# A change to a kernel

A Trainium2 kernel in Tile for eight cores. Each change is traced through the code before it is run; then its result is given, and at the end why.

## The inputs

From the reference program:

~~~python
D_MODEL = 1024
BATCH = 1
SEQ = 1024
DEPTH = 1
N_META = 16
BLOCK = 128
META_PAD = BLOCK - N_META
RET_HEADS = 4
RET_DK = D_MODEL // 8
RET_DV = D_MODEL // 4
DIFF_HEADS = 8
DIFF_HD = D_MODEL // 16
DIFF_VD = 2 * DIFF_HD
CONV_WIDTH = D_MODEL
CONV_K = 3
N_BRANCH = 3
BRANCH_W = D_MODEL
D_FF = 4 * D_MODEL
EPS = 1e-6
NEG_INF = -1e30
IN_WIDTHS = (RET_HEADS * RET_DK, RET_HEADS * RET_DK, RET_HEADS * RET_DV, RET_HEADS * RET_DV,
             2 * DIFF_HEADS * DIFF_HD, 2 * DIFF_HEADS * DIFF_HD, DIFF_HEADS * DIFF_VD,
             CONV_WIDTH, CONV_WIDTH, CONV_WIDTH, N_BRANCH * D_MODEL)
D_IN = sum(IN_WIDTHS)
kernel_name = "hybrid_retention_diffattn_shortconv_block"
_drawn_inputs = setup_float32
def setup_float32(seed: int = 0) -> dict:
    key = jax.random.key(0)
    ks = jax.random.split(key, 13)
    nrm = jax.random.normal
    f32 = jnp.float32
    return {
        "x": nrm(ks[0], (BATCH, SEQ, D_MODEL), f32),
        "meta_tokens": nrm(ks[1], (N_META, D_MODEL), f32),
        "norm1_w": 1.0 + 0.02 * nrm(ks[2], (DEPTH, D_MODEL), f32),
        "w_in": nrm(ks[3], (DEPTH, D_MODEL, D_IN), f32) * D_MODEL ** -0.5,
        "conv_w": nrm(ks[4], (DEPTH, CONV_K, CONV_WIDTH), f32) * CONV_K ** -0.5,
        "diff_lambda": 0.1 * nrm(ks[5], (DEPTH, 4, DIFF_HD), f32),
        "diff_subln_w": 1.0 + 0.02 * nrm(ks[6], (DEPTH, DIFF_VD), f32),
        "w_branch": nrm(ks[7], (DEPTH, N_BRANCH, BRANCH_W, D_MODEL), f32) * BRANCH_W ** -0.5,
        "w_out": nrm(ks[8], (DEPTH, D_MODEL, D_MODEL), f32) * D_MODEL ** -0.5,
        "norm2_w": 1.0 + 0.02 * nrm(ks[9], (DEPTH, D_MODEL), f32),
        "w_up": nrm(ks[10], (DEPTH, D_MODEL, D_FF), f32) * D_MODEL ** -0.5,
        "w_down": nrm(ks[11], (DEPTH, D_FF, D_MODEL), f32) * D_FF ** -0.5,
        "final_norm_w": 1.0 + 0.02 * nrm(ks[12], (D_MODEL,), f32),
    }
def setup_float32(seed=0):
    import zlib
    import numpy as np
    out = dict(_drawn_inputs(seed))
    spreads = {}
    factors = {'diff_subln_w': 7.148, 'norm2_w': 3.545, 'final_norm_w': 2.875}
    for name, (base, spread) in spreads.items():
        noise = np.random.default_rng([zlib.crc32(name.encode()), seed]).standard_normal(out[name].shape)
        drawn = base * np.exp(spread * noise) if base else spread * noise
        out[name] = __import__('jax').numpy.asarray(drawn.astype(out[name].dtype))
    for name, factor in factors.items():
        out[name] = (out[name] * factor).astype(out[name].dtype)
    return out
def setup_inputs():
    return {k: jnp.asarray(v).astype(jnp.bfloat16) for k, v in setup_float32(0).items()}
~~~

## The kernel

This version passes the check below.

~~~python
import contextlib
import numpy as np
import ml_dtypes
import concourse.bass as bass
import concourse.tile as tile
from concourse import mybir
BF = mybir.dt.bfloat16
F32 = mybir.dt.float32
ACT = mybir.ActivationFunctionType
ALU = mybir.AluOpType
AX = mybir.AxisListType
T = 1040
NM = 16
EPS = 1e-6
NB = 8
GRP = [list(range(8))]
def input_shard_spec():
    return {"conv_w": (None, None, ("core_a", "core_b", "hbm"))}
def _consts():
    bf = ml_dtypes.bfloat16
    sq = np.zeros((128, 256), np.float32)
    sq[:, 0:128] = np.eye(128)
    q = np.arange(128)
    sq[:, 128:256] = np.where(q[:, None] >= q[None, :], 0.0, -1e30)
    pos = np.arange(T, dtype=np.float64)
    kaug = np.zeros((8, 2, T), np.float64)
    for h in range(8):
        slope = 2.0 ** (-(h + 1))
        kaug[h, 0] = slope * 32 * (pos // 32)
        kaug[h, 1] = slope * (pos % 32)
    ret = np.zeros((8, 128, 260), np.float32)
    i = np.arange(128, dtype=np.float64)
    for c in range(8):
        h = c // 2
        lg = np.log1p(-np.exp2(-5.0 - h))
        d = i[None, :] - i[:, None]
        ret[c, :, 0:128] = np.where(d >= 0, np.exp(lg * np.maximum(d, 0)), 0.0)
        ret[c, :, 128:256] = np.exp(lg * (i + 1.0))[None, :]
        ret[c, :, 256] = np.exp(lg * (127.0 - i))
        ret[c, :, 257] = np.exp(lg * 128.0)
        ret[c, 0:16, 258] = np.exp(lg * (127.0 - np.arange(112, 128)))
    return sq.astype(bf), kaug.astype(bf), ret
def kernel(tc, ins, outs):
    nc = tc.nc
    out = outs[0]
    x = ins["x"]
    w_in = ins["w_in"]
    sq_np, kaug_np, ret_np = _consts()
    sq_d = nc.inline_tensor(sq_np, name="c_sq")
    kaug_d = nc.inline_tensor(kaug_np, name="c_kaug")
    ret_d = nc.inline_tensor(ret_np, name="c_ret")
    with tc.tile_pool(name="cst", bufs=1) as cst, \
         tc.tile_pool(name="xch", bufs=1) as xch, \
         tc.tile_pool(name="wst2", bufs=1) as wst2, \
         contextlib.ExitStack() as ctx:
        sq = cst.tile([128, 256], BF, name="sq")
        ident = sq[:, 0:128]
        mbias = sq[:, 128:256]
        rows = cst.tile([32, 128], BF, name="rows")
        colw = cst.tile([128, 32], F32, name="colw")
        mhalf = cst.tile([128, 1], F32, name="mhalf")
        ones = cst.tile([128, 128], BF, name="ones")
        gin = xch.tile([128, 8, 3, 128], BF, name="gin")
        din = xch.tile([128, 8, 128], BF, name="din")
        cin = xch.tile([128, 8, 128], BF, name="cin")
        rin = xch.tile([128, 8, 2, 128], BF, name="rin")
        def big():
            return wst2.tile([128, 8, 1024], BF, name="big", tag="big", bufs=5)
        nc.gpsimd.memset(mhalf[:], -0.5)
        nc.gpsimd.memset(ones[:], 1.0 / 256)
        def rstd_of(pool, ms, p, tag):
            r = pool.tile([128, 1], F32, name=tag, tag=tag, bufs=4)
            nc.gpsimd.tensor_tensor(r[0:p], ms, mhalf[0:p, 0:1], ALU.pow)
            return r
        with tc.tile_pool(name="sB", bufs=1, side="right") as sB, \
             tc.tile_pool(name="ps", bufs=1, space=bass.MemoryType.PSUM) as ps, \
             tc.collective(replica_groups=GRP, shared_outs=[gin[:], din[:], cin[:], rin[:]], sems=4) as cc:
            sem_g, sem_d, sem_c, sem_r = cc.sems
            poolA = tc.tile_pool(name="sA", bufs=1, side="left")
            s1 = poolA.__enter__()
            def proj_ps():
                return ps.tile([128, 512], F32, name="pj", tag="pj", bufs=2)
            def tr_ps(tag="trp"):
                return ps.tile([128, 1024], BF, name="trp", tag=tag, bufs=2)
            def xtile(name):
                return s1.tile([128, T], BF, name=name, tag="xt", bufs=5)
            def xtileB(name):
                return sB.tile([128, T], BF, name=name, tag="xtb", bufs=4)
            nc.scalar.dma_start(out=sq[:], in_=sq_d[:, :])
            xt = [xtile("xt") if t < 5 else xtileB("xt") for t in range(9)]
            for t in (1, 2, 0, 3, 4):
                src = ins["meta_tokens"][:, :] if t == 0 else x[0, (t - 1) * 128:t * 128, :]
                nc.sync.dma_start(out=xt[t][0:(NM if t == 0 else 128), 0:1024], in_=src)
            nc.scalar.dma_start(out=rows[0:8, :], in_=ins["norm1_w"][0, :].rearrange("(k p) -> k p", p=128))
            lamt = s1.tile([128, 256], BF, name="lamt", tag="lamt")
            nc.gpsimd.dma_start(out=lamt[:], in_=ins["diff_lambda"][0].rearrange("a b -> (a b)").partition_broadcast(128))
            nc.gpsimd.dma_start(out=rows[8:16, :], in_=ins["norm2_w"][0, :].rearrange("(k p) -> k p", p=128))
            nc.gpsimd.dma_start(out=rows[16:19, :], in_=ins["conv_w"][0, :, :])
            nc.gpsimd.dma_start(out=rows[19:20, :], in_=ins["diff_subln_w"][:, :])
            pid = nc.sync.partition_id()
            off = pid * 128
            hoff = (pid // 2) * 128
            wv = w_in[0].rearrange("(k p) n -> p k n", p=128)
            def wtile(pool, tag, bufs, *cols):
                w = pool.tile([128, 8, sum(c[2] for c in cols)], BF, name="w", tag=tag, bufs=bufs)
                at = 0
                for o, b, sz in cols:
                    nc.sync.dma_start(out=w[:, :, at:at + sz], in_=wv[:, :, bass.ds(o + b, sz)])
                    at += sz
                return w
            kq = [s1.tile([128, T], BF, name=f"kq{m}") for m in range(2)]
            qq = [s1.tile([128, 1024], BF, name=f"qq{m}") for m in range(2)]
            rc = s1.tile([128, 260], F32, name="rc")
            w_dq = wtile(s1, "w", 2, (off, 3072, 128))
            w_dk = wtile(s1, "w", 2, (off, 4096, 128))
            w_v = wtile(s1, "wv", 1, (off, 1024, 128), (off, 5120, 128))
            for t in range(5, 9):
                nc.sync.dma_start(out=xt[t][:, 0:1024], in_=x[0, (t - 1) * 128:t * 128, :])
            for m in range(2):
                nc.gpsimd.memset(qq[m][64:66, :], 1.0)
                nc.sync.dma_start(out=kq[m][64:66, :], in_=kaug_d[bass.ds(pid, 1), :, :].rearrange("a r t -> (a r) t"))
            w_rq = wtile(sB, "wc", 3, (hoff, 0, 128))
            w_rk = wtile(sB, "wc", 3, (hoff, 512, 128))
            nc.sync.dma_start(out=rc[:], in_=ret_d[bass.ds(pid, 1), :, :].rearrange("a p n -> (a p) n"))
            w_rg = wtile(sB, "wc", 3, (off, 2048, 128))
            w_g = wtile(sB, "wg", 1, (pid * 384, 9216, 384))
            wbr = {}
            def load_wbr(b):
                wbr[b] = big()
                nc.sync.dma_start(out=wbr[b][:], in_=ins["w_branch"][0, b].rearrange("(k p) n -> p k n", p=128))
            load_wbr(1)
            load_wbr(0)
            w_cc = wtile(sB, "wc", 3, (off, 7168, 128))
            w_cx = wtile(sB, "wc", 3, (off, 8192, 128))
            load_wbr(2)
            wout = big()
            nc.sync.dma_start(out=wout[:], in_=ins["w_out"][0].rearrange("(k p) n -> p k n", p=128))
            w_cb = wtile(sB, "wc", 3, (off, 6144, 128))
            wupv = ins["w_up"][0].rearrange("(k p) n -> p k n", p=128)
            wdnv = ins["w_down"][0].rearrange("(k p) n -> p k n", p=128)
            wup = [big()]
            nc.sync.dma_start(out=wup[0][:], in_=wupv[:, :, 0:1024])
            cps = tr_ps()
            nc.tensor.transpose(cps[:, 0:8], rows[0:8, :], ident[0:8, 0:8])
            nc.vector.tensor_copy(colw[:, 0:8], cps[:, 0:8])
            n1 = [colw[:, k:k + 1] for k in range(8)]
            cw = [colw[:, 16 + k:17 + k] for k in range(3)]
            sub_w = colw[:, 19:20]
            hT = sB.tile([128, 8, T], BF, name="hT")
            def norm_tile(t):
                p = NM if t == 0 else 128
                junk = s1.tile([128, T], BF, name="junk", tag="P", bufs=4)
                ss = s1.tile([128, 1], F32, name="ss", tag="ss", bufs=4)
                if t % 2 == 1:
                    nc.scalar.activation(junk[0:p, 0:1024], xt[t][0:p, 0:1024], ACT.Square, accum_out=ss[0:p])
                else:
                    nc.vector.scalar_tensor_tensor(junk[0:p, 0:1024], xt[t][0:p, 0:1024], 1.0, xt[t][0:p, 0:1024],
                                                   op0=ALU.mult, op1=ALU.mult, accum_out=ss[0:p])
                nc.vector.tensor_scalar(ss[0:p], ss[0:p], 1.0 / 1024, EPS, op0=ALU.mult, op1=ALU.add)
                rs = rstd_of(s1, ss[0:p], p, "rs")
                nc.vector.tensor_scalar_mul(xt[t][0:p, 0:1024], xt[t][0:p, 0:1024], rs[0:p])
            TR_TAGS = ["trp", "sp", "ov"]
            ntr = [0]
            def trans_tiles(ts, c0):
                n = sum(NM if t == 0 else 128 for t in ts)
                per = 1024 // max(n, 128)
                for k0 in range(0, 8, per):
                    pt = tr_ps(TR_TAGS[ntr[0] % 3])
                    ntr[0] += 1
                    for k in range(k0, k0 + per):
                        for i, t in enumerate(ts):
                            p = NM if t == 0 else 128
                            o = (k - k0) * (1024 // per) + i * 128
                            nc.tensor.transpose(pt[:, o:o + p], xt[t][0:p, k * 128:(k + 1) * 128], ident[0:p, 0:p])
                    for k in range(k0, k0 + per):
                        o = (k - k0) * (1024 // per)
                        if k % 2 == 0:
                            nc.vector.tensor_scalar_mul(hT[:, k, c0:c0 + n], pt[:, o:o + n], n1[k])
                        else:
                            nc.scalar.activation(hT[:, k, c0:c0 + n], pt[:, o:o + n], ACT.Copy, scale=n1[k])
            for t in (1, 2, 0, 3, 4):
                norm_tile(t)
            trans_tiles([1, 2, 3, 4], NM)
            trans_tiles([0], 0)
            for t in range(5, 9):
                norm_tile(t)
            trans_tiles([5, 6, 7, 8], NM + 512)
            META, H0, H1 = (0, NM), (NM, 512), (NM + 512, 512)
            def projT(w, chunks, evac, wo=0):
                for (c0, n) in chunks:
                    pt = proj_ps()
                    for k in range(8):
                        nc.tensor.matmul(pt[:, 0:n], lhsT=w[:, k, wo:wo + 128], rhs=hT[:, k, c0:c0 + n],
                                         start=(k == 0), stop=(k == 7))
                    evac(pt, c0, n)
            def ev_dq(pt, c0, n):
                nc.scalar.mul(qq[0][0:64, c0 - NM:c0 - NM + n], pt[0:64, 0:n], 0.125)
                nc.vector.tensor_scalar_mul(qq[1][0:64, c0 - NM:c0 - NM + n], pt[64:128, 0:n], 0.125)
            def ev_dk(pt, c0, n):
                nc.vector.tensor_copy(kq[0][0:64, c0:c0 + n], pt[0:64, 0:n])
                nc.scalar.copy(kq[1][0:64, c0:c0 + n], pt[64:128, 0:n])
            V = s1.tile([128, 9, 256], BF, name="V")
            def projV(t):
                p = NM if t == 0 else 128
                c0 = 0 if t == 0 else NM + (t - 1) * 128
                pt = proj_ps()
                for k in range(8):
                    nc.tensor.matmul(pt[0:p, 0:256], lhsT=hT[:, k, c0:c0 + p], rhs=w_v[:, k, :], start=(k == 0), stop=(k == 7))
                nc.any.tensor_copy(V[0:p, t, :], pt[0:p, 0:256])
            qT = qdT = kT = kd = None
            qT, qdT, kT, kd = xtile("qT"), xtile("qdT"), xtile("kT"), xtile("kd")
            intraT = rc[:, 0:128]
            qdec = rc[:, 128:256]
            def ev_rq(pt, c0, n):
                a = c0 - NM
                nc.scalar.copy(qT[:, a:a + n], pt[:, 0:n])
                nc.vector.tensor_mul(qdT[:, a:a + n].rearrange("p (c i) -> p c i", i=128),
                                     pt[:, 0:n].rearrange("p (c i) -> p c i", i=128),
                                     qdec.unsqueeze(1).to_broadcast([128, n // 128, 128]))
            def ev_rk(pt, c0, n):
                nc.scalar.mul(kT[:, c0:c0 + n], pt[:, 0:n], 128.0 ** -0.5)
            projT(w_dq, [H0], ev_dq)
            projT(w_dk, [META, H0], ev_dk)
            for t in range(5):
                projV(t)
            projT(w_dq, [H1], ev_dq)
            projT(w_dk, [H1], ev_dk)
            for t in range(5, 9):
                projV(t)
            cps = tr_ps()
            nc.tensor.transpose(cps[:, 0:20], rows[0:20, :], ident[0:20, 0:20])
            nc.vector.tensor_copy(colw[:, 8:20], cps[:, 8:20])
            lamp = s1.tile([128, 2, 64], F32, name="lamp", tag="A", bufs=2)
            lams = s1.tile([128, 4], F32, name="lams")
            lt = lamt[:].rearrange("p (a b c) -> p a b c", a=2, b=2)
            nc.vector.tensor_mul(lamp[:], lt[:, :, 0, :], lt[:, :, 1, :])
            nc.vector.reduce_sum(lams[:, 0:2], lamp[:], axis=AX.X)
            nc.scalar.activation(lams[:, 0:2], lams[:, 0:2], ACT.Exp)
            nc.vector.tensor_sub(lams[:, 2:3], lams[:, 1:2], lams[:, 0:1])
            nc.vector.tensor_scalar_add(lams[:, 2:3], lams[:, 2:3], -0.2)
            nlam = lams[:, 2:3]
            dsend = s1.tile([128, 8, 128], BF, name="dsend", tag="xt", bufs=5)
            bnds = [0, 400, 912, 1040]
            def attn_block(b):
                n = NM + 128 * (b + 1)
                P = []
                s1t = []
                for m in range(2):
                    S = s1.tile([128, T], F32, name="S", tag="S", bufs=2)
                    mx = s1.tile([128, 4], F32, name="mx", tag="mx", bufs=4)
                    nch = 0
                    for ci in range(3):
                        lo, hi = bnds[ci], min(bnds[ci + 1], n)
                        if lo >= n:
                            break
                        nch += 1
                        sp = ps.tile([128, 512], F32, name="sp", tag="sp", bufs=2)
                        last = hi == n
                        nc.tensor.matmul(sp[:, 0:hi - lo], lhsT=qq[m][0:66, b * 128:(b + 1) * 128], rhs=kq[m][0:66, lo:hi],
                                         start=True, stop=not last)
                        if last:
                            nc.tensor.matmul(sp[:, n - 128 - lo:n - lo], lhsT=ident, rhs=mbias, start=False, stop=True)
                        nc.vector.tensor_scalar(S[:, lo:hi], sp[:, 0:hi - lo], 1.0, -3.0e38, op0=ALU.mult, op1=ALU.max,
                                                accum_out=mx[:, ci:ci + 1])
                    nmx = s1.tile([128, 1], F32, name="nmx", tag="nmx", bufs=4)
                    nc.vector.tensor_reduce(nmx[:], mx[:, 0:nch], axis=AX.X, op=ALU.max, negate=True)
                    Pm = s1.tile([128, T], BF, name="P", tag="P", bufs=4)
                    sm = s1.tile([128, 1], F32, name="sm", tag="sm", bufs=6)
                    nc.scalar.activation(Pm[:, 0:n], S[:, 0:n], ACT.Exp, bias=nmx[:], accum_out=sm[:])
                    P.append(Pm)
                    s1t.append(sm)
                cf = s1.tile([128, 4], F32, name="cf", tag="cf", bufs=3)
                nc.vector.reciprocal(cf[:, 0:1], s1t[1][:])
                nc.vector.scalar_tensor_tensor(cf[:, 1:2], s1t[0][:], nlam, cf[:, 0:1], op0=ALU.mult, op1=ALU.mult)
                A = s1.tile([128, T], BF, name="A", tag="A", bufs=2)
                nc.vector.scalar_tensor_tensor(A[:, 0:n], P[1][:, 0:n], cf[:, 1:2], P[0][:, 0:n], op0=ALU.mult, op1=ALU.add)
                AT = s1.tile([128, 9, 128], BF, name="AT", tag="AT", bufs=2)
                pt = tr_ps()
                for kb in range(b + 1):
                    nc.tensor.transpose(pt[:, kb * 128:(kb + 1) * 128], A[:, NM + kb * 128:NM + (kb + 1) * 128], ident)
                ptm = tr_ps()
                nc.tensor.transpose(ptm[0:NM, 0:128], A[:, 0:NM], ident)
                nc.any.tensor_copy(AT[:, 0:b + 1, :].rearrange("p a c -> p (a c)"), pt[:, 0:(b + 1) * 128])
                nc.any.tensor_copy(AT[0:NM, 8, :], ptm[0:NM, 0:128])
                ov = ps.tile([128, 512], F32, name="ov", tag="ov", bufs=2)
                nc.tensor.matmul(ov[:, 0:128], lhsT=AT[0:NM, 8, :], rhs=V[0:NM, 0, 128:256], start=True, stop=False)
                for kb in range(b + 1):
                    nc.tensor.matmul(ov[:, 0:128], lhsT=AT[:, kb, :], rhs=V[:, kb + 1, 128:256], start=False, stop=kb == b)
                oj = s1.tile([128, 128], BF, name="oj", tag="oj", bufs=1)
                nc.scalar.activation(oj[:], ov[:, 0:128], ACT.Square, accum_out=cf[:, 2:3])
                nc.vector.scalar_tensor_tensor(cf[:, 3:4], s1t[0][:], EPS, s1t[0][:], op0=ALU.mult, op1=ALU.mult)
                nc.vector.scalar_tensor_tensor(cf[:, 2:3], cf[:, 2:3], 1.0 / 128, cf[:, 3:4], op0=ALU.mult, op1=ALU.add)
                rs = rstd_of(s1, cf[:, 2:3], 128, "rsd")
                on = s1.tile([128, 128], BF, name="on", tag="on", bufs=2)
                nc.vector.tensor_scalar(on[:], ov[:, 0:128], rs[:], 0.8, op0=ALU.mult, op1=ALU.mult)
                po = tr_ps()
                nc.tensor.transpose(po[:, 0:128], on[:], ident)
                nc.vector.tensor_scalar_mul(dsend[:, b, :], po[:, 0:128], sub_w)
            rsend = s1.tile([128, 8, 2, 128], BF, name="rsend")
            state = [None]
            def kdec(t0, t1):
                pk = tr_ps()
                for t in range(t0, t1):
                    p = NM if t == 0 else 128
                    c0 = 0 if t == 0 else NM + (t - 1) * 128
                    nc.tensor.transpose(pk[0:p, (t - t0) * 128:(t - t0 + 1) * 128], kT[:, c0:c0 + p], ident)
                f0 = t0
                if t0 == 0:
                    nc.vector.tensor_scalar_mul(kd[0:NM, 0:128], pk[0:NM, 0:128], rc[0:NM, 258:259])
                    f0 = 1
                nc.vector.tensor_scalar_mul(kd[:, f0 * 128:t1 * 128], pk[:, (f0 - t0) * 128:(t1 - t0) * 128], rc[:, 256:257])
            def ret_chunk(c):
                pkv = NM if c == 0 else 128
                kv = ps.tile([128, 512], F32, name="ov", tag="ov", bufs=2)
                nc.tensor.matmul(kv[:, 0:128], lhsT=kd[0:pkv, c * 128:(c + 1) * 128], rhs=V[0:pkv, c, 0:128], start=True, stop=True)
                stn = s1.tile([128, 128], F32, name="st", tag="st", bufs=2)
                if c == 0:
                    nc.vector.tensor_copy(stn[:], kv[:, 0:128])
                else:
                    nc.vector.scalar_tensor_tensor(stn[:], state[0][:], rc[:, 257:258], kv[:, 0:128], op0=ALU.mult, op1=ALU.add)
                state[0] = stn
                sb = s1.tile([128, 128], BF, name="sb", tag="sb", bufs=2)
                nc.gpsimd.tensor_copy(sb[:], stn[:])
                sc = ps.tile([128, 512], F32, name="ov", tag="ov", bufs=2)
                nc.tensor.matmul(sc[:, 0:128], lhsT=kT[:, NM + c * 128:NM + (c + 1) * 128], rhs=qT[:, c * 128:(c + 1) * 128],
                                 start=True, stop=True)
                scm = s1.tile([128, 128], BF, name="scm", tag="scm", bufs=2)
                nc.vector.tensor_mul(scm[:], sc[:, 0:128], intraT)
                yp = ps.tile([128, 512], F32, name="ov", tag="ov", bufs=2)
                nc.tensor.matmul(yp[:, 0:128], lhsT=V[:, c + 1, 0:128], rhs=scm[:], start=True, stop=False)
                nc.tensor.matmul(yp[:, 0:128], lhsT=sb[:], rhs=qdT[:, c * 128:(c + 1) * 128], start=False, stop=True)
                nc.any.tensor_copy(rsend[:, c, 0, :], yp[:, 0:128])
            for b in range(2):
                attn_block(b)
            projT(w_rq, [H0], ev_rq)
            projT(w_rk, [META, H0], ev_rk)
            kdec(0, 5)
            for b in range(2, 4):
                attn_block(b)
                ret_chunk(2 * (b - 2))
                ret_chunk(2 * (b - 2) + 1)
            projT(w_rq, [H1], ev_rq)
            projT(w_rk, [H1], ev_rk)
            kdec(5, 8)
            for b in range(4, 6):
                attn_block(b)
                ret_chunk(2 * (b - 2))
                ret_chunk(2 * (b - 2) + 1)
            def ev_rg(pt, c0, n):
                b0 = (c0 - NM) // 128
                th = sB.tile([128, 512], F32, name="th", tag="th", bufs=2)
                nc.scalar.activation(th[:, 0:n], pt[:, 0:n], ACT.Tanh, scale=0.5)
                nc.vector.scalar_tensor_tensor(rsend[:, b0:b0 + 4, 1, :], th[:, 0:n].rearrange("p (s f) -> p s f", s=4), 1.0,
                                               pt[:, 0:n].rearrange("p (s f) -> p s f", s=4), op0=ALU.add, op1=ALU.mult)
            projT(w_rg, [H0, H1], ev_rg)
            cc.remote_dma_broadcast_einops(rin[:].rearrange("p s a f -> p s (a f)"), rsend[:].rearrange("p s a f -> p s (a f)"),
                                           remote_sem=sem_r, rearrange="R p S f -> S p R f")
            for b in range(6, 8):
                attn_block(b)
            cc.remote_dma_broadcast_einops(din[:], dsend[:], remote_sem=sem_d, rearrange="R p S f -> S p R f")
            cc.wait_inc(sem_r, 16, acquire=[rin[:]])
            yc = s1.tile([128, 8, 128], BF, name="yc", tag="xt", bufs=5)
            ysq = s1.tile([128, 8, 128], BF, name="ysq", tag="xt", bufs=5)
            rsl = s1.tile([128, 4], F32, name="rsl")
            rv = rin[:].rearrange("p (h e) a f -> p e a h f", e=2)
            ycv = yc[:].rearrange("p (h e) f -> p e h f", e=2)
            yqv = ysq[:].rearrange("p (h e) f -> p e h f", e=2)
            def v4(t):
                return t[:].rearrange("p (h f) -> p h f", h=4)
            pm = ps.tile([128, 512], F32, name="sp", tag="sp", bufs=2)
            for e in range(2):
                nc.tensor.matmul(pm[:], lhsT=ones[:], rhs=rv[:, e, 0], start=(e == 0), stop=(e == 1))
            for e in range(2):
                nc.vector.tensor_sub(ycv[:, e], rv[:, e, 0], v4(pm))
                nc.scalar.activation(yqv[:, e], ycv[:, e], ACT.Square)
            pv = ps.tile([128, 512], F32, name="sp", tag="sp", bufs=2)
            for h in range(4):
                for e in range(2):
                    nc.tensor.matmul(pv[:, h:h + 1], lhsT=ysq[:, 2 * h + e, :], rhs=ones[:, 0:1], start=(e == 0), stop=(e == 1))
            nc.vector.tensor_scalar(rsl[:, 0:4], pv[:, 0:4], EPS, None, op0=ALU.add)
            nc.gpsimd.tensor_tensor(rsl[:, 0:4], rsl[:, 0:4], mhalf[:].to_broadcast([128, 4]), ALU.pow)
            dg = s1.tile([128, 4, 128], BF, name="dg", tag="xt", bufs=5)
            for h in range(4):
                nc.vector.tensor_scalar_mul(dg[:, h, :], ident, rsl[:, h:h + 1])
            rb = ps.tile([128, 512], F32, name="sp", tag="sp", bufs=2)
            nc.tensor.matmul(rb[:], lhsT=ones[:], rhs=dg[:].rearrange("p h f -> p (h f)"), start=True, stop=True)
            for e in range(2):
                nc.vector.scalar_tensor_tensor(ycv[:, e], ycv[:, e], 128.0, v4(rb), op0=ALU.mult, op1=ALU.mult)
                nc.vector.tensor_mul(rv[:, e, 0], ycv[:, e], rv[:, e, 1])
            poolA.__exit__(None, None, None)
            s2w = ctx.enter_context(tc.tile_pool(name="s2w", bufs=1, side="left", reuse_waits="tile"))
            late = [s2w.tile([128, 8, 1024], BF, name=f"late{i}") for i in range(4)]
            for i in range(2):
                nc.sync.dma_start(out=late[i][:], in_=wupv[:, :, (i + 1) * 1024:(i + 2) * 1024])
            wup += late[0:3]
            gsend = sB.tile([128, 8, 3, 128], BF, name="gsend")
            for gi in range(3):
                def ev_g(pt, c0, n, gi=gi):
                    th = sB.tile([128, 512], F32, name="th", tag="th", bufs=2)
                    nc.scalar.activation(th[:, 0:n], pt[:, 0:n], ACT.Tanh, scale=0.5)
                    b0 = (c0 - NM) // 128
                    nc.vector.tensor_scalar(gsend[:, b0:b0 + 4, gi, :], th[:].rearrange("p (s f) -> p s f", s=4), 0.5, 0.5,
                                            op0=ALU.mult, op1=ALU.add)
                projT(w_g, [H0, H1], ev_g, wo=gi * 128)
            cc.remote_dma_broadcast_einops(gin[:].rearrange("p s a f -> p s (a f)"), gsend[:].rearrange("p s a f -> p s (a f)"),
                                           remote_sem=sem_g, rearrange="R p S f -> S p R f")
            ccs, u, y0, y1 = xtileB("ccs"), xtileB("u"), xtileB("y0"), xtileB("y1")
            csend = sB.tile([128, 8, 128], BF, name="csend", tag="xtb", bufs=4)
            def ev_cc(pt, c0, n):
                nc.scalar.copy(ccs[:, c0:c0 + n], pt[:, 0:n])
            projT(w_cc, [META, H0, H1], ev_cc)
            def ev_cx(pt, c0, n):
                nc.vector.tensor_mul(u[:, c0:c0 + n], pt[:, 0:n], ccs[:, c0:c0 + n])
            projT(w_cx, [META, H0, H1], ev_cx)
            y2 = xtileB("y2")
            nc.vector.tensor_scalar_mul(y0[:, 0:1024], u[:, NM - 2:NM - 2 + 1024], cw[0])
            nc.vector.scalar_tensor_tensor(y1[:, 0:1024], u[:, NM - 1:NM - 1 + 1024], cw[1], y0[:, 0:1024], op0=ALU.mult, op1=ALU.add)
            nc.vector.scalar_tensor_tensor(y2[:, 0:1024], u[:, NM:NM + 1024], cw[2], y1[:, 0:1024], op0=ALU.mult, op1=ALU.add)
            cflat = csend[:].rearrange("p s f -> p (s f)")
            def ev_cb(pt, c0, n):
                nc.vector.tensor_mul(cflat[:, c0 - NM:c0 - NM + n], pt[:, 0:n], y2[:, c0 - NM:c0 - NM + n])
            projT(w_cb, [H0, H1], ev_cb)
            cc.remote_dma_broadcast_einops(cin[:], csend[:], remote_sem=sem_c, rearrange="R p S f -> S p R f")
            for i in (2, 3):
                nc.gpsimd.tensor_copy(late[i][:, 0, 0:1], csend[:, 7, 127:128])
                nc.sync.dma_start(out=late[i][:], in_=wupv[:, :, 3072:4096] if i == 2 else wdnv[:, 0:8, :])
            cc.wait_inc(sem_d, 16, acquire=[din[:]])
            cc.wait_inc(sem_g, 16, acquire=[gin[:]])
            cc.wait_inc(sem_c, 16, acquire=[cin[:]])
        with tc.tile_pool(name="s2", bufs=1, side="right", reuse_waits="tile") as s2, \
             tc.tile_pool(name="ps2", bufs=1, space=bass.MemoryType.PSUM) as ps2:
            xr = s2.tile([128, 1024], BF, name="xr")
            fnw = s2.tile([128, 1024], BF, name="fnw")
            nc.sync.dma_start(out=xr[:], in_=x[0, bass.ds(off, 128), :])
            nc.sync.dma_start(out=fnw[:], in_=ins["final_norm_w"][:].partition_broadcast(128))
            wdn = late[3:]
            for i in range(1, 4):
                w = big()
                nc.sync.dma_start(out=w[:], in_=wdnv[:, i * 8:(i + 1) * 8, :])
                wdn.append(w)
            def pb():
                return ps2.tile([128, 512], F32, name="pb", tag="pb", bufs=4)
            ginf = gin[:].rearrange("p s a f -> p (s a f)")
            acc = s2.tile([128, 1024], F32, name="acc")
            mT = s2.tile([128, 8, 128], BF, name="mT")
            mTf = mT[:].rearrange("p k f -> p (k f)")
            def branch(bi, b, act):
                for jh in range(2):
                    pt = pb()
                    for jj in range(4):
                        j = jh * 4 + jj
                        for k in range(8):
                            nc.tensor.matmul(pt[:, jj * 128:(jj + 1) * 128], lhsT=wbr[b][:, k, j * 128:(j + 1) * 128],
                                             rhs=act[:, k, :], start=(k == 0), stop=(k == 7))
                    sl = slice(jh * 512, (jh + 1) * 512)
                    g = ginf[:, b * 1024 + jh * 512:b * 1024 + (jh + 1) * 512]
                    if bi == 0:
                        nc.vector.tensor_mul(acc[:, sl], pt[:], g)
                    else:
                        tm = s2.tile([128, 512], F32, name="tm", tag="tm", bufs=2)
                        nc.vector.tensor_mul(tm[:], pt[:], g)
                        nc.vector.tensor_add((mTf if bi == 2 else acc)[:, sl], tm[:], acc[:, sl])
            branch(0, 1, din)
            branch(1, 0, rin[:, :, 0])
            branch(2, 2, cin)
            x1 = s2.tile([128, 1024], F32, name="x1")
            h2 = s2.tile([128, 1024], BF, name="h2", tag="h2")
            h2T = s2.tile([128, 8, 128], BF, name="h2T")
            sst = s2.tile([128, 12], F32, name="sst")
            jk = s2.tile([128, 512], BF, name="jk", tag="jk", bufs=2)
            for j in range(2):
                sl = slice(j * 512, (j + 1) * 512)
                pt = pb()
                for k in range(8):
                    nc.tensor.matmul(pt[:], lhsT=mT[:, k, :], rhs=wout[:, k, sl], start=(k == 0), stop=(k == 7))
                nc.vector.tensor_add(h2[:, sl], pt[:], xr[:, sl])
                nc.vector.tensor_add(x1[:, sl], pt[:], xr[:, sl])
                pt2 = ps2.tile([128, 1024], BF, name="pt2", tag="pt2", bufs=2)
                for k in range(4):
                    nc.tensor.transpose(pt2[:, k * 128:(k + 1) * 128], h2[:, j * 512 + k * 128:j * 512 + (k + 1) * 128], ident)
                for k in range(4):
                    kk = j * 4 + k
                    if k % 2 == 0:
                        nc.vector.tensor_scalar_mul(h2T[:, kk, :], pt2[:, k * 128:(k + 1) * 128], colw[:, 8 + kk:9 + kk])
                    else:
                        nc.scalar.activation(h2T[:, kk, :], pt2[:, k * 128:(k + 1) * 128], ACT.Copy, scale=colw[:, 8 + kk:9 + kk])
            for j in range(2):
                nc.scalar.activation(jk[:], x1[:, j * 512:(j + 1) * 512], ACT.Square, accum_out=sst[:, j:j + 1])
            nc.vector.tensor_add(sst[:, 2:3], sst[:, 0:1], sst[:, 1:2])
            nc.vector.tensor_scalar(sst[:, 2:3], sst[:, 2:3], 1.0 / 1024, EPS, op0=ALU.mult, op1=ALU.add)
            nc.vector.reciprocal(sst[:, 3:4], sst[:, 2:3])
            uT = s2.tile([128, 32, 128], BF, name="uT")
            for f4 in range(8):
                pt = pb()
                for fi in range(4):
                    f = f4 * 4 + fi
                    for k in range(8):
                        nc.tensor.matmul(pt[:, fi * 128:(fi + 1) * 128], lhsT=wup[f // 8][:, k, (f % 8) * 128:(f % 8 + 1) * 128],
                                         rhs=h2T[:, k, :], start=(k == 0), stop=(k == 7))
                rl = s2.tile([128, 512], F32, name="rl", tag="rl", bufs=2)
                nc.scalar.activation(rl[:], pt[:], ACT.Relu)
                nc.vector.tensor_mul(uT[:, f4 * 4:(f4 + 1) * 4, :].rearrange("p a c -> p (a c)"), rl[:], rl[:])
            x2 = s2.tile([128, 1024], F32, name="x2")
            parts = [(0, 512), (512, 256), (768, 256)]
            for pi, (c0, n) in enumerate(parts):
                pd = ps2.tile([128, 512], F32, name="pd", tag="pd", bufs=2)
                for f in range(32):
                    nc.tensor.matmul(pd[:, 0:n], lhsT=uT[:, f, :], rhs=wdn[f // 8][:, f % 8, c0:c0 + n], start=(f == 0), stop=(f == 31))
                nc.vector.scalar_tensor_tensor(x2[:, c0:c0 + n], pd[:, 0:n], sst[:, 3:4], x1[:, c0:c0 + n], op0=ALU.mult, op1=ALU.add)
                jk = s2.tile([128, 512], BF, name="jk", tag="jk", bufs=2)
                nc.scalar.activation(jk[:, 0:n], x2[:, c0:c0 + n], ACT.Square, accum_out=sst[:, 4 + pi:5 + pi])
            nc.vector.tensor_scalar(sst[:, 7:8], sst[:, 4:5], sst[:, 5:6], EPS * 1024, op0=ALU.add, op1=ALU.add)
            nc.vector.tensor_scalar(sst[:, 8:9], sst[:, 7:8], sst[:, 6:7], 1.0 / 1024, op0=ALU.add, op1=ALU.mult)
            rs3 = rstd_of(s2, sst[:, 8:9], 128, "rs3")
            fo = s2.tile([128, 1024], BF, name="fo")
            nc.vector.scalar_tensor_tensor(fo[:], x2[:], rs3[:], fnw[:], op0=ALU.mult, op1=ALU.mult)
            ev = big()
            with tc.collective(replica_groups=GRP, shared_outs=[ev[:]], sems=1) as c2:
                (recv,) = c2.sems
                c2.remote_dma_broadcast_einops(ev[:], fo[:], remote_sem=recv, repeat="R p f -> S p R f")
                c2.wait_inc(recv, 16, acquire=[ev[:]])
            nc.sync.dma_start(out=out[0].rearrange("(r p) f -> p r f", p=128), in_=ev[:])
~~~

## The check

Each version is built for the chip and then run in the instruction-level simulator with its race detector on. The run must end, and the outputs must be finite and agree with the reference within bounds. A version can fail by a data race, a semaphore race, a deadlock, NaN or inf, wrong values, a read of memory that it has not written, or a refusal by the build. The simulator fills memory that was never written with NaN and refuses most reads of bytes that still belong to an earlier tile. Tile gives a tile its slot at its first write; tiles of one tag take their slots in the order in which the code first writes them, while other ready work may be reordered; a deadlock over slots is found when the kernel is built.

## Change 1, to the kernel above

~~~diff
--- before.py
+++ after.py
@@ -4,6 +4,7 @@
 import concourse.bass as bass
 import concourse.tile as tile
 from concourse import mybir
+from concourse.libnrt import ArmIdentity, get_dma_mask_from_physical
 BF = mybir.dt.bfloat16
 F32 = mybir.dt.float32
 ACT = mybir.ActivationFunctionType
@@ -16,6 +17,10 @@
 GRP = [list(range(8))]
 def input_shard_spec():
     return {"conv_w": (None, None, ("core_a", "core_b", "hbm"))}
+def _chip_peers():
+    arms = [ArmIdentity(k, n=512) for k in range(512)]
+    at = {(a.node_id_4, a.logical): a.pa for a in arms}
+    return {int(a): [at[a.node_id_4, a.logical - a.logical % 8 + r] for r in range(8)] for a in arms}
 def _consts():
     bf = ml_dtypes.bfloat16
     sq = np.zeros((128, 256), np.float32)
@@ -423,7 +428,6 @@
             cc.remote_dma_broadcast_einops(cin[:], csend[:], remote_sem=sem_c, rearrange="R p S f -> S p R f")
             for i in (2, 3):
                 nc.gpsimd.tensor_copy(late[i][:, 0, 0:1], csend[:, 7, 127:128])
-                nc.sync.dma_start(out=late[i][:], in_=wupv[:, :, 3072:4096] if i == 2 else wdnv[:, 0:8, :])
             cc.wait_inc(sem_d, 16, acquire=[din[:]])
             cc.wait_inc(sem_g, 16, acquire=[gin[:]])
             cc.wait_inc(sem_c, 16, acquire=[cin[:]])
@@ -433,6 +437,8 @@
             fnw = s2.tile([128, 1024], BF, name="fnw")
             nc.sync.dma_start(out=xr[:], in_=x[0, bass.ds(off, 128), :])
             nc.sync.dma_start(out=fnw[:], in_=ins["final_norm_w"][:].partition_broadcast(128))
+            nc.sync.dma_start(out=late[2][:], in_=wupv[:, :, 3072:4096])
+            nc.sync.dma_start(out=late[3][:], in_=wdnv[:, 0:8, :])
             wdn = late[3:]
             for i in range(1, 4):
                 w = big()
@@ -515,8 +521,15 @@
             fo = s2.tile([128, 1024], BF, name="fo")
             nc.vector.scalar_tensor_tensor(fo[:], x2[:], rs3[:], fnw[:], op0=ALU.mult, op1=ALU.mult)
             ev = big()
+            peers = _chip_peers()
             with tc.collective(replica_groups=GRP, shared_outs=[ev[:]], sems=1) as c2:
                 (recv,) = c2.sems
-                c2.remote_dma_broadcast_einops(ev[:], fo[:], remote_sem=recv, repeat="R p f -> S p R f")
-                c2.wait_inc(recv, 16, acquire=[ev[:]])
+                for arm in tc.SwitchCoreId([mybir.EngineType.Pool], n=512):
+                    rank = arm.logical % 8
+                    masks = [get_dma_mask_from_physical(p.phys, peers[int(arm)][0].phys) for p in peers[int(arm)]]
+                    dst = peers[int(arm)][0]
+                    c2.remote_dma(ev[:, rank, :], fo[:], remote_sem=recv, pid=dst.pnc, routing_id=dst.rid,
+                                  dma_engine_mask=masks[rank])
+                    if rank == 0:
+                        c2.wait_inc(recv, sum(m.bit_count() for m in masks), acquire=[ev[:]])
             nc.sync.dma_start(out=out[0].rearrange("(r p) f -> p r f", p=128), in_=ev[:])
~~~

### Trace

**Step 1. The hunks in order.**
- The import adds `ArmIdentity` and `get_dma_mask_from_physical`.
- `_chip_peers()` is Python at build time. It maps each of 512 arms to the physical addresses of the eight cores of its group.
- The loop over `i in (2, 3)` loses its load into `late[i]` and keeps the one-column gpsimd copy.
- After the `xr` and `fnw` loads, two sync loads appear. They fill `late[2]` from `wupv[:, :, 3072:4096]` and `late[3]` from `wdnv[:, 0:8, :]`.
- The tail drops `remote_dma_broadcast_einops(ev[:], fo[:], ...)`. In its place is a `SwitchCoreId` on Pool over 512 arms, with one `remote_dma` per arm into `ev[:, rank, :]` of `peers[int(arm)][0]`, and a `wait_inc` only under `if rank == 0`. Touched: `ev` (tag `big`, 5 slots), `fo` and semaphore `recv`. The final store to `out` stays.

**Step 2. The moved weight loads.** Do the readers still find the right bytes? `wup` is `[big, late[0], late[1]]` plus `late[2]`, through `wup += late[0:3]`. For f = 0, `wup[0]` is read. For f = 16, `wup[2]` is `late[1]`. For f = 31, `f // 8` = 3 gives `late[2]`, which holds columns 3072 to 4095. `wdn = late[3:]` makes `wdn[0]` equal to `late[3]` with down rows k = 0..7, and the three `big` tiles hold 8..31. Both loads precede the matmuls in the code, so the read-after-write is tracked. The contents are unchanged.

**Step 3. The slots of `late[2]` and `late[3]`.** Their first write is still `nc.gpsimd.tensor_copy(late[i][:, 0, 0:1], csend[:, 7, 127:128])`, which takes each slot. The load then overwrites the whole tile, a write after write on different engines that Tile orders with a semaphore. Could the later place in the sync queue close a cycle? `xr` and `fnw` lie in `s2`, over memory of the closed `sB`. They wait for readers of `sB` such as the sends and the conv work, none of which needs the loads into `late[2]` or `late[3]`. The loads finish without needing anything behind them. No cycle forms.

**Step 4. Slots of `big`.** Order of first writes: `wbr[1]`, `wbr[0]`, `wbr[2]`, `wout`, `wup[0]` fill slots 0 to 4. The three down tiles take slots freed by the three branch matrices. `ev` is the ninth and takes a freed slot, that of `wout` in order of allocation. Before the exchange, that slot holds weight data of an earlier tile on every core. `wout` was last read by the `wout[:, k, sl]` matmuls, long before `fo`, so the slot is free and no space is added. Shape `[128, 8, 1024]` bf16 is 16 KiB per partition, as before.

**Step 5. Who sends what, by rank.** `rank = arm.logical % 8`, and `dst = peers[int(arm)][0]` for every arm.
- Rank 0: `fo` goes to core 0, `ev[:, 0, :]`.
- Rank 3: `fo` goes to core 0, `ev[:, 3, :]`.
- Rank 7: `fo` goes to core 0, `ev[:, 7, :]`.

Each slice is `[128, 1024]`, like `fo`. The eight slices are disjoint and fill core 0's `ev`. Core 0 therefore holds all 1024 rows, and `"(r p) f -> p r f"` puts slice r at rows 128r, matching the offset `pid * 128`.

**Step 6. The count on core 0.** The earlier wait was for 16. Now it is `sum(m.bit_count() for m in masks)`, with `masks[r]` computed for the route from peer r to peer 0, and sender r uses exactly `masks[rank]`. If each engine in a mask posts one increment on the remote semaphore, core 0 receives exactly that sum and the wait is met only when all eight have landed. The Trainium skill's "DMA: Bandwidth & Descriptors" says each participating engine's last descriptor is a strongly ordered +1 that lands after that engine's data. It does not describe the mask argument here, and the body of `remote_dma` is not printed. The total needs all contributions, so no subset of senders can meet it early.

**Step 7. Readiness of the receiver.** Could a peer write core 0's `ev` while `wout` is still read there? The exchange stays inside `tc.collective(..., shared_outs=[ev[:]])`, which names the same buffer as before and covers all eight ranks. The inner code of its ready signals is left out. Nothing printed takes core 0 out of it.

**Step 8. Cores 1 to 7 after the switch.** Take rank 3. Its arm runs one `remote_dma`, whose destination is core 0's memory. `if rank == 0` is false, so it has no wait and no `acquire=[ev[:]]`. Does any core write rank 3's own `ev`? From Step 5, all eight destinations are `peers[int(arm)][0]`. The answer is none: not a slice, not a byte. The deleted broadcast was the only writer of that tile on ranks 1 to 7.

**Step 9. The reader on those cores.** The last line, `nc.sync.dma_start(out=out[0].rearrange("(r p) f -> p r f", p=128), in_=ev[:])`, stands outside the switch and outside any rank test, so all eight cores execute it. On rank 3 it reads 16 KiB per partition of `ev`, which was never filled under that name. From Step 4 the bytes there are those of an earlier `big` tile. They are finite weights, so NaN is not what appears. The check refuses most reads of bytes that still belong to an earlier tile, and this is such a read on seven cores. Could the name `ev` in `shared_outs` count as a write? It names a buffer peers may write; no transfer reaches it on these cores.

**Step 10. Had the read been let through.** Ranks 1 to 7 would store old weight bytes in their `out`. Compared with the reference, those values would be wrong. Whether outputs of cores other than 0 are compared is not printed, so a run that tolerates the read and inspects only core 0 would pass.

**Step 11. Remaining neighbours.** `fo` is written by VectorE and read by the Pool-issued DMA, a tracked dependency. Core 0's store follows the wait through `acquire=[ev[:]]`. On ranks 1 to 7 `recv` gets no increment and has no wait, so no core hangs on it. The 512 arms are long code but name only core-local operands.

**Step 12. Weighing.** The weight moves are sound, and core 0's gather is complete and counted consistently. The fault met first, on every schedule, is the unconditional store reading `ev` on ranks 1 to 7, where nothing has written the tile. Forecast: a refused read of another tile's data. Wrong values come second. A pass is left only if the stale read is not noticed and the other cores' outputs are ignored.

Verdict before the run: it reads memory that it has not written, or goes out of bounds (chance of passing: 27 in 100).

### Result

The version read memory that it had not written, or went out of bounds.

~~~text
concourse.bass_interp.WorkerFailure: Worker process crashed during simulation: 3 (exit code 1), 8 (exit code 1)
Worker 3 raised RuntimeError: Attempt to read data for sbuf tensor big_2107 (id: 288) accessed memory that's potentially conflicting with
- big_188 (line 73, id: 42)
(The other workers' errors are in this exception's `raised`, and on stderr.)
~~~

## Why change 1 failed

Another version passed the same check. Against the failing version:

~~~diff
--- before.py
+++ after.py
@@ -532,4 +532,5 @@
                                   dma_engine_mask=masks[rank])
                     if rank == 0:
                         c2.wait_inc(recv, sum(m.bit_count() for m in masks), acquire=[ev[:]])
-            nc.sync.dma_start(out=out[0].rearrange("(r p) f -> p r f", p=128), in_=ev[:])
+            with tc.If(pid == 0):
+                nc.sync.dma_start(out=out[0].rearrange("(r p) f -> p r f", p=128), in_=ev[:])
~~~

Every arm sends `fo` to `dst = peers[int(arm)][0]`, so only core 0's `ev` is filled, in the slices `ev[:, rank, :]`. The deleted broadcast gave every core all eight slices. On ranks 1 to 7 nothing now writes `ev`, yet the store `in_=ev[:]` stands outside the switch and runs on all eight cores.

`ev` is the ninth `big` tile on five slots, so its slot holds bytes of an earlier tile. Worker 3's message says just that: reading `big_2107` meets `big_188`. It does not say which earlier matrix `big_188` is. The passing version differs only in the guard on the store of `ev`, so `big_2107` is `ev`.

The deciding rule is the checker's, as the check states and the message shows: most reads of bytes that still belong to an earlier tile are refused, this store's among them.

`with tc.If(pid == 0):` removes the read on the seven cores. It cures it: only the core that holds the gathered rows stores. Those cores then write no `out`, and the check accepted that.

On a chip, seven cores would store stale weight bytes into `out` (not run). Whether anything uses those copies, or whether they overlap core 0's, is not printed, so the harm is unclear.

The trace in hindsight. The forecast was right. Steps 8 and 9 decided it: no writer of `ev` on ranks 1 to 7, and an unconditional store.

Step 11 is false twice. "On ranks 1 to 7 `recv` gets no increment and has no wait": the store comes after the join, so it waits for the largest total over the arms, and the join pads the other arms up to it; hence no hang. "name only core-local operands": the destination is core 0's, through `pid=dst.pnc`.

Step 10's doubt is settled in part: the passing version leaves the other ranks' `out` unwritten and passes. Wrong values there, the second fault, are gone with the store. Steps 6 and 7 rested on left-out lines, the body of `remote_dma` and the ready signals; the pass of the other version agrees with them in the simulator only.

To carry over. When a broadcast to all cores is narrowed to a gather on one core, list every later read of the received tile and check that each runs only on the core that is still written. An absent wait in an arm and a finished join do not put data in the tile.
